# A change to a kernel

A Trainium2 kernel in Tile for eight cores. Each change is traced through the code before it is run; then its result is given, and at the end why.

## The inputs

From the reference program:

~~~python
D_MODEL = 1024
BATCH = 1
SEQ = 256
DEPTH = 1
HEAD_DIM = 64
ROPE_THETA = 10000.0
NORM_EPS = 1e-6
NEG = -1e30
NSA_HEADS = 12
NSA_KV_GROUPS = 3
NSA_HPG = NSA_HEADS // NSA_KV_GROUPS
CMP_BLOCK = 32
CMP_STRIDE = 16
CMP_HIDDEN = 256
SLC_BLOCK = 64
SLC_TOPK = 16
WIN_SIZE = 512
SLC_Q_BLOCK = 64
WIN_Q_BLOCK = 128
DIL_PAIRS = ((128, 1), (512, 4), (2048, 16))
DIL_GROUPS = len(DIL_PAIRS)
DIL_HPG = 4
DIL_HEADS = DIL_GROUPS * DIL_HPG
DIL_NKEYS = max(w // d + 1 for w, d in DIL_PAIRS)
DIL_Q_BLOCK = 128
D_FF = 4 * D_MODEL
Q_A_COLS = NSA_HEADS * HEAD_DIM
KV_A_COLS = NSA_KV_GROUPS * HEAD_DIM
GATE_A_COLS = 3 * NSA_HEADS
QKV_B_COLS = DIL_HEADS * HEAD_DIM
IN_SIZES = (Q_A_COLS, KV_A_COLS, KV_A_COLS, KV_A_COLS, KV_A_COLS, KV_A_COLS, KV_A_COLS,
            GATE_A_COLS, QKV_B_COLS, QKV_B_COLS, QKV_B_COLS, D_MODEL, D_MODEL)
IN_COLS = sum(IN_SIZES)
SPLIT_POINTS = tuple(int(c) for c in np.cumsum(IN_SIZES)[:-1])
_drawn_inputs = setup_float32
def setup_float32(seed: int = 0) -> dict:
    key = jax.random.key(0)
    ks = jax.random.split(key, 21)
    L = DEPTH
    def nrm(k, shape, scale):
        return scale * jax.random.normal(k, shape, jnp.float32)
    def gain(k, n):
        return 1.0 + 0.02 * jax.random.normal(k, (L, n), jnp.float32)
    return {
        "x": jax.random.normal(ks[0], (BATCH, SEQ, D_MODEL), jnp.float32),
        "norm1_g": gain(ks[1], D_MODEL),
        "w_in": nrm(ks[2], (L, D_MODEL, IN_COLS), D_MODEL ** -0.5),
        "q_norm_a": gain(ks[3], HEAD_DIM),
        "k_norm_cmp": gain(ks[4], HEAD_DIM),
        "k_norm_slc": gain(ks[5], HEAD_DIM),
        "k_norm_win": gain(ks[6], HEAD_DIM),
        "cmp_k_pos": nrm(ks[7], (L, CMP_BLOCK, HEAD_DIM), 0.2),
        "cmp_k_w1": nrm(ks[8], (L, CMP_BLOCK * HEAD_DIM, CMP_HIDDEN), (CMP_BLOCK * HEAD_DIM) ** -0.5),
        "cmp_k_w2": nrm(ks[9], (L, CMP_HIDDEN, HEAD_DIM), CMP_HIDDEN ** -0.5),
        "cmp_v_pos": nrm(ks[10], (L, CMP_BLOCK, HEAD_DIM), 0.2),
        "cmp_v_w1": nrm(ks[11], (L, CMP_BLOCK * HEAD_DIM, CMP_HIDDEN), (CMP_BLOCK * HEAD_DIM) ** -0.5),
        "cmp_v_w2": nrm(ks[12], (L, CMP_HIDDEN, HEAD_DIM), CMP_HIDDEN ** -0.5),
        "q_norm_b": gain(ks[13], HEAD_DIM),
        "k_norm_b": gain(ks[14], HEAD_DIM),
        "w_o_a": nrm(ks[15], (L, Q_A_COLS, D_MODEL), Q_A_COLS ** -0.5),
        "w_o_b": nrm(ks[16], (L, DIL_HPG * HEAD_DIM, D_MODEL), (DIL_HPG * HEAD_DIM) ** -0.5),
        "w_out": nrm(ks[17], (L, D_MODEL, D_MODEL), D_MODEL ** -0.5),
        "norm2_g": gain(ks[18], D_MODEL),
        "w_up": nrm(ks[19], (L, D_MODEL, D_FF), D_MODEL ** -0.5),
        "w_down": nrm(ks[20], (L, D_FF, D_MODEL), D_FF ** -0.5),
    }
def setup_float32(seed=0):
    import zlib
    import numpy as np
    out = dict(_drawn_inputs(seed))
    spreads = {}
    factors = {'norm1_g': 8.0,
     'q_norm_a': 8.0,
     'k_norm_cmp': 21.825,
     'k_norm_slc': 8.0,
     'k_norm_win': 8.0,
     'cmp_k_pos': 4.916,
     'q_norm_b': 8.0,
     'k_norm_b': 8.0,
     'norm2_g': 9.471,
     'cmp_v_pos': 6.636}
    for name, (base, spread) in spreads.items():
        noise = np.random.default_rng([zlib.crc32(name.encode()), seed]).standard_normal(out[name].shape)
        drawn = base * np.exp(spread * noise) if base else spread * noise
        out[name] = __import__('jax').numpy.asarray(drawn.astype(out[name].dtype))
    for name, factor in factors.items():
        out[name] = (out[name] * factor).astype(out[name].dtype)
    return out
def setup_inputs():
    return {k: jnp.asarray(v).astype(jnp.bfloat16) for k, v in setup_float32(0).items()}
~~~

## The kernel

This version passes the check below. Parts that the changes do not touch are left out, as marked.

~~~python
import numpy as np
import ml_dtypes
import concourse.bass as bass
from concourse import mybir
BF = mybir.dt.bfloat16
F16 = mybir.dt.float16
F32 = mybir.dt.float32
ALU = mybir.AluOpType
ACTF = mybir.ActivationFunctionType
AX = mybir.AxisListType
EPS = 1e-6
NEG = -1e30
# ... lines 13 to 24 left out
T_E = 1024
T_CM = T_E + 128
# ... lines 27 to 29 left out
def _tables():
    bf = ml_dtypes.bfloat16
    half = 32
    inv = 10000.0 ** (-np.arange(half, dtype=np.float64) / half)
    tok = np.arange(128)[:, None] + 128 * np.arange(2)[None, :]
    ang = tok[:, :, None] * inv
    cos, sin = np.cos(ang), np.sin(ang)
    t16 = np.zeros((128, 128 + 256), np.float16)
    t16[:, 0:128] = np.eye(128)
    cs = np.stack([np.concatenate([cos, cos], -1), np.concatenate([-sin, sin], -1)], 1)
    t16[:, 128:] = cs.reshape(128, 256)
    idb = np.eye(128).astype(bf)
    cend = 16 * np.arange(15) + 31
    angc = np.tile(cend, 3)[:, None] * inv
    tc32 = np.zeros((45, 132), np.float32)
    tc32[:, 0:64] = 8 * np.concatenate([np.cos(angc), np.cos(angc)], -1)
# ... lines 46 to 52 stand in the diff
        qt = 128 * (t // 16) + 16 * c + t % 16
        d = qt[:, None] - keys[None, :]
        masks = [d >= 0, (d >= 0) & (d <= 128), (d >= 0) & (d % 4 == 0), (d >= 0) & (d % 16 == 0)]
        for i, m in enumerate(masks):
# ... lines 57 to 65 stand in the diff
        gb[qt < 31, :, 0] = NEG
        t32[c, :, T_GB:T_GB + 9] = gb.reshape(32, 9)
    return t16, idb, tc32, t32.astype(bf), sel.astype(bf)
def kernel(tc, ins, outs):
    nc = tc.nc
    x = ins["x"][0]
    out = outs[0][0]
    w_in = ins["w_in"][0].rearrange("(k p) c -> p k c", p=128)
    t16_np, idb_np, tc32_np, t32_np, sel_np = _tables()
    t16_d = nc.inline_tensor(t16_np, name="t16_d")
    idb_d = nc.inline_tensor(idb_np, name="idb_d")
    tc32_d = nc.inline_tensor(tc32_np, name="tc32_d")
# ... lines 78 to 80 left out
    with tc.sbuf_pool(name="sb", bufs=1) as sb, tc.psum_pool(name="ps", bufs=1) as pp:
        def st(shape, dt, name):
            return sb.tile(shape, dt, name=name, tag=name)
        def pw(shape, dt, name):
            return pp.tile(shape, dt, name=name, tag="w", bufs=4)
        def pt(shape, dt, name):
            return pp.tile(shape, dt, name=name, tag="t", bufs=2)
        def pg(shape, dt, name):
            return pp.tile(shape, dt, name=name, tag="g", bufs=1)
        def pc(shape, dt, name):
            return pp.tile(shape, dt, name=name, tag="c", bufs=1)
        idb = st([128, 128], BF, "idb")
        x_sb = st([128, 2, 1024], BF, "x_sb")
        wv = st([128, 8, 256], BF, "wv")
        wk = st([128, 8, 256], BF, "wk")
        wq = st([128, 8, 256], BF, "wq")
        w1 = st([64, 2, 32, 32], BF, "w1")
# ... lines 98 to 107 stand in the diff
        wg = st([128, 8, 36], BF, "wg")
        wga = st([128, 8, 256], BF, "wga")
# ... lines 110 to 112 left out
        wout = st([128, 8, 128], BF, "wout")
        wup = st([128, 8, 512], BF, "wup")
        wdn = st([128, 4, 1024], BF, "wdn")
        vall = st([128, 8, 390], F16, "vall")
        kall = st([128, 8, 3, 128], F16, "kall")
        qz = st([128, 2, 8, 96], F16, "qz")
        gall = st([64, 8, 45], F16, "gall")
        yall = [st([128, 8, 128], BF, f"yall{i}") for i in range(2)]
# ... lines 121 to 127 stand in the diff
        zb = st([128, 512], BF, "zb")
        epsb = st([128, 1], F32, "epsb")
        eps64 = st([128, 1], F32, "eps64")
        vs = st([128, 3, 2, 65], F16, "vs")
        vall5 = vall[:].rearrange("p r (i b d) -> p r i b d", i=3, b=2)
# ... lines 133 to 139 stand in the diff
        nc.vector.memset(zb[:], 0.0)
# ... lines 141 to 155 stand in the diff
                v = base_lo + e * 192 + (pid // 4) * (base_hi - base_lo)
                v = v + (pid // 5 + pid // 6 + pid // 7) * (step_hi - 192)
                if fix7:
                    v = v - (pid // 7) * fix7
# ... lines 160 to 170 stand in the diff
            nc.vector.memset(vs[:, :, :, 64:65], 1.0)
            nc.vector.memset(w2b[:], 0.0)
            def warm(n):
                wps = pw([128, 512], F32, "wps")
                for _ in range(n):
                    nc.tensor.matmul(wps[:], zb[:, 0:128], zb[:], start=True, stop=True)
            def hold(ap):
# ... lines 178 to 183 stand in the diff
            xTs = []
            for b in range(2):
                xT = pt([128, 8, 128], BF, "xT")
                for k in range(8):
                    nc.tensor.transpose(xT[:, k, :], x_sb[:, b, 128 * k:128 * k + 128], idb[:])
                xTs.append(xT)
                if b == 0:
# ... lines 191 to 211 stand in the diff
                for k in range(8):
                    nc.tensor.matmul(psc[:, 128 * b:128 * b + 128], wkc[:, k, :], hT[:, k, 128 * b:128 * b + 128], start=k == 0, stop=k == 7)
            def proj(ps, w, b):
                for k in range(8):
                    nc.tensor.matmul(ps[b][:], hT[:, k, 128 * b:128 * b + 128], w[:, k, 0:192], start=k == 0, stop=k == 7)
            def project(w, name):
                ps = [pw([128, 192], F32, f"{name}{b}") for b in range(2)]
                for b in range(2):
# ... lines 220 to 231 stand in the diff
            Ct = st([128, 2, 2, 64], F16, "Ct")
            Stt = st([128, 2, 2, 64], F16, "Stt")
            def tables(j):
                nc.gpsimd.tensor_tensor(Ct[:, j], cosT, gsb[:, j:j + 1, :].broadcast_to([128, 2, 64]), ALU.mult)
# ... lines 236 to 248 stand in the diff
                    nc.scalar.activation(self.raw[:, b], self.ps[b][:].rearrange("p (i d) -> p i d", i=3), ACTF.Copy, scale=rr[:, b:b + 1])
                def squares(self, b):
# ... lines 251 to 258 stand in the diff
                    raw = self.raw
                    nc.vector.tensor_tensor(ta[:], raw[:, b], Ct[:, j, b:b + 1, :].broadcast_to([128, 3, 64]), ALU.mult)
                    nc.vector.tensor_tensor(tb[:, :, 0:32], raw[:, b, :, 32:64], Stt[:, j, b:b + 1, 0:32].broadcast_to([128, 3, 32]), ALU.mult)
                    nc.vector.tensor_tensor(tb[:, :, 32:64], raw[:, b, :, 0:32], Stt[:, j, b:b + 1, 32:64].broadcast_to([128, 3, 32]), ALU.mult)
                    self.t[b] = (ta, tb)
                def join(self, b):
                    ta, tb = self.t[b]
# ... lines 266 to 275 stand in the diff
            K.squares(1)
            K.norms()
            K.rotate(1, 0)
            K.rotate(1, 1)
# ... lines 280 to 290 stand in the diff
            for b in range(2):
                nc.gpsimd.tensor_tensor(
                    hTo[:, :, b, :], hT[:].rearrange("p k (b t) -> p k b t", b=2)[:, :, b, bass.ds(pidg * 16, 16)],
                    rbo[:, b:b + 1, :].broadcast_to([128, 8, 16]), ALU.mult)
            K.join(1)
            kn = st([128, 3, 2, 64], F16, "kn")
            for b in range(2):
                K.scale(kn, b)
            psq = project(wq, "psq")
            kTp = pt([128, 3, 128], F16, "kTp")
# ... lines 301 to 303 left out
            kT = st([128, 3, 128], F16, "kT")
            Q = Heads(psq, "q")
            Q.evac(0)
            Q.squares(0)
            Q.evac(1)
# ... lines 309 to 319 stand in the diff
                Q.scale(qn, b)
            for b in range(2):
                nc.scalar.activation(vs[:, :, b, 0:64], psv[b][:].rearrange("p (i d) -> p i d", i=3), ACTF.Copy, scale=rr[:, b:b + 1])
            E32 = t32[:, T_E:T_E + 128]
# ... lines 324 to 330 stand in the diff
                    for e in range(2):
                        nc.tensor.transpose(qTp[64 * e:64 * e + 64, i, b, :], qn[:, i, b, :], id16)
            qT = st([128, 8, 3, 2, 16], F16, "qT")
            for i in range(3):
                eng = nc.vector.tensor_copy if i != 1 else nc.scalar.copy
                eng(qT[:, :, i].rearrange("p s b t -> p b s t"), qTp[:, i].rearrange("p b (s t) -> p b s t", s=8))
            for hf in range(2):
                cc.remote_dma_broadcast_einops(
                    qz[64 * hf:64 * hf + 64, hf], qT[64 * hf:64 * hf + 64].rearrange("p s i b t -> p (s i b t)"),
                    remote_sem=sq, rearrange="R p (S f) -> S p R f")
            cc.remote_dma_broadcast_einops(vall[:], vs[:].rearrange("p i b d -> p (i b d)"), remote_sem=sv, repeat="R p f -> S p R f")
# ... lines 342 to 349 stand in the diff
            hps = pc([64, 4, 15], F32, "hps")
            for t in range(32):
                for kv in (1, 0):
# ... lines 353 to 358 stand in the diff
            z = st([64, 45], F32, "z")
            nc.scalar.activation(z[:], hf2[:, 0:45], ACTF.Identity, bias=hb[:])
# ... lines 361 to 363 left out
            nc.vector.tensor_tensor(z2[:], zc[:], zc[:], ALU.mult)
            nc.vector.tensor_scalar(z2[:], z2[:], 0.044715, 1.0, ALU.mult, ALU.add)
            nc.vector.tensor_tensor(z2[:], z2[:], zc[:], ALU.mult)
            thz = st([64, 45], F32, "thz")
            nc.scalar.activation(thz[:], z2[:], ACTF.Exp, scale=-2 * 0.7978845608028654)
            nc.scalar.activation(thz[:], thz[:], ACTF.Ln, bias=1.0)
            nc.scalar.activation(thz[:], thz[:], ACTF.Exp, scale=-1.0)
            ge = st([64, 45], F16, "ge")
            nc.vector.tensor_tensor(ge[:], z[:], thz[:], ALU.mult)
            cc.remote_dma_broadcast_einops(gall[:], ge[:], remote_sem=sg, repeat="R p f -> S p R f")
            hold(wga[0:1, 0, 128:129])
            nc.sync.dma_start(out=wga[:, :, 128:256], in_=w_in[:, :, bass.ds(5284 + pid * 128, 128)])
            nc.sync.dma_start(out=wga[:, :, 0:128], in_=w_in[:, :, bass.ds(4260 + pid * 128, 128)])
            woa = ins["w_o_a"][0]
# ... lines 378 to 381 left out
                )
# ... lines 383 to 388 stand in the diff
            nc.gpsimd.tensor_tensor(Sc[:, 0:32], tcc[:, 64:96], kncb[:, 32:64], ALU.mult)
            nc.gpsimd.tensor_tensor(Sc[:, 32:64], tcc[:, 96:128], kncb[:, 0:32], ALU.mult)
            P = st([128, 9, 256], BF, "P")
            PT = st([128, 9, 2, 128], BF, "PT")
            nm = st([128, 9], F32, "nm")
            nmp = st([128, 2], F32, "nmp")
            qf = qz[:].rearrange("p b r f -> p b (r f)")
            cc.wait_inc(sk, 16, acquire=[kall[:]])
            cc.wait_inc(sq, 32, acquire=[qz[:]])
            SD = []
            for half in range(2):
                n = 2 - half
                S = pw([128, n, 256], F32, "SD")
                nc.tensor.matmul(S[:], E32, t32[:, 256 + 512 * half:256 + 512 * half + 256 * n].rearrange("p (n k) -> p n k", n=n),
# ... lines 403 to 412 left out
            def score(g):
                S = pw([128, 2, 256], F32, "S")
                nc.tensor.matmul(S[:], E32, t32[:, 0:256].unsqueeze(1).broadcast_to([32, 2, 256]), start=True, stop=False, skip_group_check=True)
                for b in range(2):
                    for kd in range(2):
                        nc.tensor.matmul(S[:, kd, 128 * b:128 * b + 128], qf[:, b, 128 * g:128 * g + 128], kall[:, 4 + kd, g, :],
                                         start=False, stop=b == 1 and kd == 1, skip_group_check=True)
                SN.append(S)
            def top(g):
                nc.vector.tensor_reduce(nm[:, 2 * g:2 * g + 2], SN[g][:], AX.X, ALU.max, negate=True)
            def expo(g, kd):
                u = 2 * g + kd
                nc.scalar.activation(P[:, u, :], SN[g][:, kd, :], ACTF.Exp, bias=nm[:, u:u + 1])
            def turn(u0, n):
                pT = pt([128, n, 2, 128], BF, "pT")
                for u in range(n):
                    for b in range(2):
                        nc.tensor.transpose(pT[:, u, b, :], P[:, u0 + u, 128 * b:128 * b + 128], idb[:])
                return pT
            def unturn(eng, u0, n, pT):
                eng(PT[:, u0:u0 + n], pT[:])
            def values(g):
                O = pw([128, 2, 65], F32, "O")
                for kd in range(2):
                    for b in range(2):
                        nc.tensor.matmul(O[:, kd, :], PT[:, 2 * g + kd, b, :], vall5[:, 4 + kd, g, b, :],
                                         start=kd == 0 and b == 0, stop=b == 1, skip_group_check=True)
                return O
            def weights(g, O):
                nc.vector.scalar_tensor_tensor(cf[:, g, :], thn3[:, g, 1:3], 1.0, O[:, :, 64], ALU.add, ALU.mult)
                nc.vector.reciprocal(cf[:, g, :], cf[:, g, :])
# ... lines 444 to 462 stand in the diff
            rdd = st([128, 1], F32, "rdd")
            ssc = st([45, 1], F32, "ssc")
            rsc = st([45, 1], F32, "rsc")
            kcr = st([45, 128], F32, "kcr")
            ka = st([45, 64], F32, "ka")
            kb = st([45, 64], F32, "kb")
            kcn = st([45, 64], F16, "kcn")
            vcb = st([45, 3, 64], BF, "vcb")
            kcTs = st([64, 45], F16, "kcTs")
# ... lines 472 to 474 left out
            cfc = st([128, 3], F32, "cfc")
# ... lines 476 to 480 left out
            gz = st([128, 2, 256], F32, "gz")
            tha = st([128, 2, 256], F32, "tha")
            score(0)
            score(1)
            for half in range(2):
                nc.vector.tensor_reduce(nmp[:, half:half + 1], SD[half][:].rearrange("p n k -> p (n k)"), AX.X, ALU.max, negate=True)
            nc.vector.tensor_tensor(nm[:, 6:7], nmp[:, 0:1], nmp[:, 1:2], ALU.min)
            for half in range(2):
# ... lines 489 to 508 stand in the diff
                for k in range(8):
                    nc.tensor.matmul(
                        gns[32 * h:32 * h + 32, :].rearrange("p (g j) -> p g j", g=3),
# ... lines 512 to 538 stand in the diff
            Od = pw([128, 65], F32, "Od")
            for h in range(4):
                for gp in range(3):
                    for b in range(2):
# ... lines 543 to 569 stand in the diff
            combine(1, O1)
            pcT = pt([45, 128], BF, "pcT")
            nc.tensor.transpose(pcT[:], Pc[:].rearrange("p g c -> p (g c)"), idb[:])
            nc.scalar.copy(PcT[:], pcT[:])
            weights(2, O2)
            combine(2, O2)
# ... lines 576 to 581 stand in the diff
                nc.tensor.transpose(yTp[:], y[:, 2 * pr:2 * pr + 2].rearrange("p i d -> p (i d)"), idb[:])
                if pr == 0:
                    nc.scalar.copy(yT[:, pr], yTp[:])
                else:
                    nc.vector.tensor_copy(yT[:, pr], yTp[:])
# ... lines 587 to 602 stand in the diff
            xTo = st([128, 256], F32, "xTo")
            g2f = st([128, 1], F32, "g2f")
            xTg = st([128, 256], F32, "xTg")
            nc.scalar.copy(xTo[:], xoT[:])
            nc.scalar.copy(g2f[:], g2[:])
            nc.scalar.activation(xTg[:], xTo[:], ACTF.Copy, scale=g2f[:])
            warm(2)
# ... lines 610 to 616 left out
            cc.wait_inc(sy[0], 16, acquire=[yall[0][:]])
# ... lines 618 to 620 left out
            cc.wait_inc(sy[1], 16, acquire=[yall[1][:]])
            for b in range(2):
# ... lines 623 to 631 left out
                cc.remote_dma_broadcast_einops(mall[b][:], mT[:, b], remote_sem=sm[b], repeat="R p f -> S p R f")
# ... lines 633 to 635 left out
            for b in range(2):
                bt = slice(128 * b, 128 * b + 128)
                cc.wait_inc(sm[b], 16, acquire=[mall[b][:]])
# ... lines 639 to 641 left out
                nc.vector.scalar_tensor_tensor(x2g[:, b], psX[:], g2f[:], xTg[:, bt], ALU.mult, ALU.add)
                cc.remote_dma_broadcast_einops(h2all[b][:], x2g[:, b], remote_sem=sh[b], repeat="R p f -> S p R f")
                nc.vector.tensor_tensor(x2s[:, b], psX[:], xTo[:, bt], ALU.add)
            for b in range(2):
                cc.remote_dma_broadcast_einops(x2o[b][:], x2s[:, b], remote_sem=sx[b], rearrange="R p (S f) -> S p R f")
            hold(wdn[0:1, 0, 0:1])
            nc.sync.dma_start(out=wdn[:], in_=wdnv)
            bsp = pc([128, 128], F32, "bsp")
            E2 = t32[:, T_E2:T_E2 + 128]
            nc.tensor.matmul(bsp[:], E2, E2, start=True, stop=True)
            bs = st([128, 128], F32, "bs")
            nc.scalar.copy(bs[:], bsp[:])
            warm(4)
# ... lines 655 to 661 stand in the diff
                    cc.wait_inc(sx[b], 16, acquire=[x2o[b][:]])
                    nc.tensor.transpose(x2t[:, b, :], x2o[b][:].rearrange("p n t -> p (n t)"), idb[:])
                nc.vector.tensor_copy(x2k[:], x2t[:])
                for b in range(2):
                    nc.scalar.activation(junk[:, 0:128], x2k[:, b], ACTF.Square, accum_out=ss2[:, b:b + 1])
            def residual_end():
                sp2 = pc([128, 2], F32, "sp2")
                nc.tensor.matmul(sp2[:], bs[:], ss2[:], start=True, stop=True)
                nc.vector.tensor_scalar(r2[:], sp2[:], 1.0 / 1024, EPS, ALU.mult, ALU.add)
                nc.vector.reciprocal(r2[:], r2[:])
            uT = st([128, 4, 256], BF, "uT")
            for b in range(2):
                bt = slice(128 * b, 128 * b + 128)
                cc.wait_inc(sh[b], 16, acquire=[h2all[b][:]])
                for mp in range(2):
                    psU = pw([128, 2, 128], F32, "psU")
                    for mm in range(2):
                        m = 2 * mp + mm
                        for k in range(8):
                            nc.tensor.matmul(psU[:, mm, :], wup[:, k, 128 * m:128 * m + 128], h2all[b][:, k, :], start=k == 0, stop=k == 7)
# ... lines 682 to 710 stand in the diff
~~~

## The check

Each version is built for the chip and then run in the instruction-level simulator with its race detector on. The run must end, and the outputs must be finite and agree with the reference within bounds. A version can fail by a data race, a semaphore race, a deadlock, NaN or inf, wrong values, a read of memory that it has not written, or a refusal by the build. The simulator fills memory that was never written with NaN and refuses most reads of bytes that still belong to an earlier tile. Tile gives a tile its slot at its first write; tiles of one tag take their slots in the order in which the code first writes them, while other ready work may be reordered; a deadlock over slots is found when the kernel is built.

## Change 1, to the kernel above

~~~diff
--- before.py
+++ after.py
@@ -46,7 +46,7 @@
     tc32[:, 64:128] = 8 * np.concatenate([-np.sin(angc), np.sin(angc)], -1)
     tc32[:, 128:131] = 1.0 * (np.arange(45)[:, None] // 15 == np.arange(3)[None, :])
     t32 = np.zeros((8, 32, T_W), np.float32)
-    sel = np.zeros((8, 5, 256), np.float32)
+    sel = np.zeros((8, 3, 256), np.float32)
     keys = np.arange(256)
     for c in range(8):
         t = np.arange(32)
@@ -57,9 +57,9 @@
             t32[c, :, 256 * i:256 * i + 256] = np.where(m, 0.0, NEG)
         t32[c, :, T_E:T_E + 128] = np.tile(np.eye(32), (1, 4))
         t32[c, 0:16, T_E2:T_E2 + 128] = np.tile(np.eye(16), (1, 8))
-        sel[c, 0 if c < 4 else 1, 0:128] = 1.0
-        kt = 4 if c < 4 else (2 if c == 4 else 3)
-        sel[c, kt, 128:256] = 8.0
+        sel[c, 0 if c < 4 else 1, 0:128] = 0.125
+        kt = 2 if c < 4 else (0 if c == 4 else 1)
+        sel[c, kt, 128:256] = 1.0
         cm = np.where(cend[None, :] <= qt[:, None], 0.0, NEG)
         t32[c, :, T_CM:T_CM + 45] = np.tile(cm, (1, 3))
         gb = np.zeros((32, 3, 3), np.float32)
@@ -98,10 +98,10 @@
         wkc = st([128, 8, 64], BF, "wkc")
         t16 = st([128, 384], F16, "t16")
         t32 = st([32, T_W], BF, "t32")
-        selt = st([5, 256], BF, "selt")
+        selt = st([3, 256], BF, "selt")
         tcc = st([45, 132], F32, "tcc")
         g1r = st([8, 128], BF, "g1r")
-        gains = st([5, 64], BF, "gains")
+        gains = [st([2, 64], BF, "gainq"), st([3, 64], BF, "gaink")]
         kncb = st([45, 64], BF, "kncb")
         pos = st([32, 2, 64], BF, "pos")
         w2b = st([64, 8, 128], BF, "w2b")
@@ -121,7 +121,7 @@
         mall = [st([128, 8, 128], BF, f"mall{i}") for i in range(2)]
         h2all = [st([128, 8, 128], BF, f"h2all{i}") for i in range(2)]
         x2o = [st([128, 8, 16], BF, f"x2o{i}") for i in range(2)]
-        rs = [st([128, 8, 128], BF, f"rs{i}") for i in range(2)]
+        rs = [st([128, 8, w], BF, f"rs{i}") for i, w in enumerate((128, 64, 64))]
         gath = [st([128, 8, 128], BF, f"gath{i}") for i in range(2)]
         kcall = st([64, 8, 256], F16, "kcall")
         ones = st([128, 128], F16, "ones")
@@ -133,7 +133,7 @@
         cmgr = tc.collective(
             replica_groups=[list(range(8))],
             shared_outs=[kcall[:], vall[:], kall[:], qz[:], gall[:]] + [t[:] for l in (yall, mall, h2all, x2o, rs, gath) for t in l],
-            sems=17,
+            sems=19,
         )
         order = tc.manual_schedule(engines={ET.PE, ET.Activation, ET.DVE, ET.Pool, ET.SP})
         order.__enter__()
@@ -141,15 +141,16 @@
         nc.vector.memset(qz[:], 0.0)
         nc.scalar.dma_start(out=x_sb[:, 0], in_=x[0:128, :])
         nc.scalar.dma_start(out=idb[:], in_=idb_d[:, :])
+        nc.scalar.dma_start(out=x_sb[:, 1], in_=x[128:256, :])
         nc.scalar.dma_start(out=g1r[:], in_=ins["norm1_g"][0].rearrange("(k p) -> k p", p=128))
-        nc.scalar.dma_start(out=x_sb[:, 1], in_=x[128:256, :])
         nc.scalar.preload_act_table_set("natural_log_exp_and_others")
-        for i, n in enumerate(["q_norm_a", "q_norm_b", "k_norm_slc", "k_norm_win", "k_norm_b"]):
-            nc.gpsimd.dma_start(out=gains[i:i + 1, :], in_=ins[n][:, :])
+        for j, i, n in ((1, 0, "k_norm_slc"), (1, 1, "k_norm_win"), (1, 2, "k_norm_b"), (0, 0, "q_norm_a"), (0, 1, "q_norm_b")):
+            nc.gpsimd.dma_start(out=gains[j][i:i + 1, :], in_=ins[n][:, :])
         pid = nc.sync.partition_id()
         with cmgr as cc:
             sc_, sv, sk, sq, sg, *rest = cc.sems
-            sy, sm, sh, sx, sr, sf = (rest[2 * i:2 * i + 2] for i in range(6))
+            sy, sm, sh, sx = (rest[2 * i:2 * i + 2] for i in range(4))
+            sr, sf = rest[8:11], rest[11:14]
             pidg = nc.gpsimd.partition_id()
             def win(base_lo, base_hi, step_hi, fix7):
                 e = pid % 4
@@ -160,11 +161,17 @@
                 return nc.s_assert_within(v, 0, 6052, skip_runtime_bounds_check_because="the index is in range(8)")
             nc.sync.dma_start(out=selt[:], in_=sel_d[bass.ds(pid, 1), :, :].rearrange("o t c -> (o t) c"))
             nc.sync.dma_start(out=wk[:], in_=w_in[:, :, bass.ds(win(2724, 1152, 384, 0), 256)])
+            nc.sync.dma_start(out=t16[:], in_=t16_d[:, :])
             nc.sync.dma_start(out=wkc[:], in_=w_in[:, :, bass.ds(768 + 64 * pid - 64 * (pid // 4), 64)])
-            nc.sync.dma_start(out=t16[:], in_=t16_d[:, :])
             nc.sync.dma_start(out=wq[:], in_=w_in[:, :, bass.ds(win(0, 1956, 192, 0), 256)])
             nc.sync.dma_start(out=t32[:], in_=t32_d[bass.ds(pid, 1), :, :].rearrange("o t c -> (o t) c"))
+            nc.sync.dma_start(out=kncb[:], in_=ins["k_norm_cmp"][0:1, :].broadcast_to([45, 64]))
+            nc.sync.dma_start(out=tcc[:], in_=tc32_d[:, :])
             nc.sync.dma_start(out=wv[:], in_=w_in[:, :, bass.ds(win(3492, 1344, 384, 0), 256)])
+            nc.sync.dma_start(out=pos[:, 0, :], in_=ins["cmp_k_pos"][0])
+            nc.sync.dma_start(out=pos[:, 1, :], in_=ins["cmp_v_pos"][0])
+            for kv, n in ((1, "cmp_v_w1"), (0, "cmp_k_w1")):
+                nc.sync.dma_start(out=w1[:, kv], in_=ins[n][0].rearrange("(t d) h -> d t h", d=64))
             nc.vector.memset(epsb[:], EPS)
             nc.vector.memset(eps64[:], 64 * EPS)
             nc.vector.memset(ones[:], 1.0)
@@ -178,6 +185,11 @@
                 nc.gpsimd.memset(ap, 0.0)
             warm(6)
             g1T = st([128, 8], F32, "g1T")
+            gsb = st([128, 2, 64], F32, "gsb")
+            def gains_of(j):
+                gps = pc([128, 64], F32, "gps")
+                nc.tensor.matmul(gps[:], selt[0:2 + j, 128 * j:128 * j + 128], gains[j][:], start=True, stop=True)
+                return gps
             hT = st([128, 8, 256], F16, "hT")
             ssx = st([128, 2], F32, "ssx")
             junk = st([128, 1024], BF, "junk")
@@ -191,21 +203,18 @@
                     g1ps = pc([128, 8], BF, "g1ps")
                     nc.tensor.transpose(g1ps[:], g1r[:], idb[0:8, 0:8])
                     nc.vector.tensor_copy(g1T[:], g1ps[:])
+                gpk = gains_of(1)
                 nc.scalar.activation(junk[:], x_sb[:, b, :], ACTF.Square, accum_out=ssx[:, b:b + 1])
+                if b == 0:
+                    nc.scalar.copy(gsb[:, 1], gpk[:])
                 for hh in range(2):
                     nc.vector.tensor_tensor(hT[:, 4 * hh:4 * hh + 4, 128 * b:128 * b + 128], xT[:, 4 * hh:4 * hh + 4],
                                             g1T[:, 4 * hh:4 * hh + 4].unsqueeze(2).broadcast_to([128, 4, 128]), ALU.mult)
             rr = st([128, 2], F32, "rr")
+            rb = st([128, 256], F32, "rb")
             dgr = st([128, 2, 128], F16, "dgr")
-            gsb = st([128, 2, 64], F32, "gsb")
-            gps = pc([128, 2, 64], F32, "gps")
-            for j in range(2):
-                nc.tensor.matmul(gps[:, j, :], selt[:, 128 * j:128 * j + 128], gains[:], start=True, stop=True)
             nc.scalar.activation(rr[:], ssx[:], ACTF.Ln, scale=1.0 / 1024, bias=epsb[:])
             nc.scalar.activation(rr[:], rr[:], ACTF.Exp, scale=-0.5)
-            nc.scalar.copy(gsb[:], gps[:])
-            for b in range(2):
-                nc.scalar.activation(dgr[:, b, :], idb[:], ACTF.Copy, scale=rr[:, b:b + 1])
             psc = pw([64, 256], F32, "psc")
             psk = [pw([128, 192], F32, f"psk{b}") for b in range(2)]
             def proj_c(b):
@@ -220,12 +229,8 @@
                     proj(ps, w, b)
                 return ps
             proj(psk, wk, 0)
+            gpq = gains_of(0)
             proj(psk, wk, 1)
-            rbp = pg([128, 2, 128], F32, "rbp")
-            for b in range(2):
-                nc.tensor.matmul(rbp[:, b, :], ones[:], dgr[:, b, :], start=True, stop=True)
-            proj_c(0)
-            proj_c(1)
             cosT = t16[:, 128:256].rearrange("p (b d) -> p b d", b=2)
             sinT = t16[:, 256:384].rearrange("p (b d) -> p b d", b=2)
             id16 = t16[:, 0:128]
@@ -236,13 +241,13 @@
                 nc.gpsimd.tensor_tensor(Stt[:, j, :, 0:32], sinT[:, :, 0:32], gsb[:, j:j + 1, 32:64].broadcast_to([128, 2, 32]), ALU.mult)
                 nc.gpsimd.tensor_tensor(Stt[:, j, :, 32:64], sinT[:, :, 32:64], gsb[:, j:j + 1, 0:32].broadcast_to([128, 2, 32]), ALU.mult)
             tables(1)
-            tables(0)
             class Heads:
                 def __init__(self, ps, nm):
                     self.ps, self.nm = ps, nm
                     self.raw = st([128, 2, 3, 64], F16, f"raw{nm}")
                     self.ssq = st([128, 2, 3], F32, f"ssq{nm}")
-                    self.rsd = st([128, 2, 3], F32, f"rsd{nm}")
+                    self.lns = st([128, 2, 3], F32, f"lns{nm}")
+                    self.rsd = st([128, 2, 3], F16, f"rsd{nm}")
                     self.sqr = st([128, 3, 64], F16, f"sqr{nm}")
                     self.t = [None, None]
                 def evac(self, b):
@@ -251,8 +256,8 @@
                     for i in range(3):
                         nc.scalar.activation(junk[:, 64 * i:64 * i + 64], self.raw[:, b, i, :], ACTF.Square, accum_out=self.ssq[:, b, i:i + 1])
                 def norms(self):
-                    nc.scalar.activation(self.rsd[:], self.ssq[:], ACTF.Ln, bias=eps64[:])
-                    nc.scalar.activation(self.rsd[:], self.rsd[:], ACTF.Exp, scale=-0.5)
+                    nc.scalar.activation(self.lns[:], self.ssq[:], ACTF.Ln, scale=1.0 / 64, bias=epsb[:])
+                    nc.scalar.activation(self.rsd[:], self.lns[:], ACTF.Exp, scale=-0.5)
                 def rotate(self, j, b):
                     ta = st([128, 3, 64], F16, f"ta{self.nm}{b}")
                     tb = st([128, 3, 64], F16, f"tb{self.nm}{b}")
@@ -266,10 +271,18 @@
                     nc.vector.tensor_tensor(ta[:], ta[:], tb[:], ALU.add)
                 def scale(self, out, b):
                     nc.vector.tensor_tensor(out[:, :, b, :], self.t[b][0][:], self.rsd[:, b, :].unsqueeze(2).broadcast_to([128, 3, 64]), ALU.mult)
-            rb = st([128, 256], F32, "rb")
             kcs = st([64, 256], F16, "kcs")
             K = Heads(psk, "k")
             K.evac(0)
+            nc.scalar.copy(gsb[:, 0], gpq[:])
+            tables(0)
+            for b in range(2):
+                nc.scalar.activation(dgr[:, b, :], idb[:], ACTF.Copy, scale=rr[:, b:b + 1])
+            rbp = pg([128, 2, 128], F32, "rbp")
+            for b in range(2):
+                nc.tensor.matmul(rbp[:, b, :], ones[:], dgr[:, b, :], start=True, stop=True)
+            proj_c(0)
+            proj_c(1)
             K.squares(0)
             K.evac(1)
             nc.scalar.copy(rb[:], rbp[:].rearrange("p b t -> p (b t)"))
@@ -280,11 +293,6 @@
             K.join(0)
             nc.vector.tensor_tensor(kcs[:], psc[:], rb[0:64, :], ALU.mult)
             cc.remote_dma_broadcast_einops(kcall[:], kcs[:], remote_sem=sc_, repeat="R p f -> S p R f")
-            hold(pos[0:1, 0, 0:1])
-            nc.sync.dma_start(out=pos[:, 0, :], in_=ins["cmp_k_pos"][0])
-            nc.sync.dma_start(out=pos[:, 1, :], in_=ins["cmp_v_pos"][0])
-            for kv, n in ((1, "cmp_v_w1"), (0, "cmp_k_w1")):
-                nc.sync.dma_start(out=w1[:, kv], in_=ins[n][0].rearrange("(t d) h -> d t h", d=64))
             hTo = st([128, 8, 2, 16], F16, "hTo")
             rbo = st([128, 2, 16], F32, "rbo")
             nc.gpsimd.tensor_copy(rbo[:], rb[:].rearrange("p (b t) -> p b t", b=2)[:, :, bass.ds(pidg * 16, 16)])
@@ -309,11 +317,11 @@
             Q.rotate(0, 0)
             nc.vector.tensor_copy(kT[:], kTp[:])
             cc.remote_dma_broadcast_einops(kall[:], kT[:], remote_sem=sk, repeat="R p i k -> S p R i k")
-            nc.vector.tensor_tensor(Q.sqr[:], Q.raw[:, 1], Q.raw[:, 1], ALU.mult)
+            nc.gpsimd.tensor_tensor(Q.sqr[:], Q.raw[:, 1], Q.raw[:, 1], ALU.mult)
+            Q.rotate(0, 1)
             Q.join(0)
             nc.vector.tensor_reduce(Q.ssq[:, 1, :], Q.sqr[:], AX.X, ALU.add)
             Q.norms()
-            Q.rotate(0, 1)
             Q.join(1)
             qn = st([128, 3, 2, 64], F16, "qn")
             for b in range(2):
@@ -324,7 +332,6 @@
             pop = pc([64, 2, 32], BF, "pop")
             for kv in range(2):
                 nc.tensor.transpose(pop[:, kv], pos[:, kv], idb[0:32, 0:32])
-            warm(2)
             qTp = pt([128, 3, 2, 128], F16, "qTp")
             for b in range(2):
                 for i in range(3):
@@ -342,8 +349,6 @@
             hold(w2b[0:1, 0, 0:1])
             nc.sync.dma_start(out=w2b[0:32, :, 0:64], in_=ins["cmp_k_w2"][0].rearrange("(r h) d -> h r d", h=32))
             nc.sync.dma_start(out=w2b[32:64, :, 64:128], in_=ins["cmp_v_w2"][0].rearrange("(r h) d -> h r d", h=32))
-            nc.sync.dma_start(out=kncb[:], in_=ins["k_norm_cmp"][0:1, :].broadcast_to([45, 64]))
-            nc.sync.dma_start(out=tcc[:], in_=tc32_d[:, :])
             nc.sync.dma_start(out=wg[:], in_=w_in[:, :, 1920:1956])
             cc.wait_inc(sc_, 16, acquire=[kcall[:]])
             nc.scalar.copy(kcall[:].rearrange("p (kv s) t -> p kv s t", kv=2)[:, :, 3, 0:32], pop[:])
@@ -353,6 +358,7 @@
                     nc.tensor.matmul(
                         hps[32 * kv:32 * kv + 32], w1[:, kv, t, :],
                         kcall[:, 4 * kv:4 * kv + 4, t:t + 225:16], start=t == 0, stop=t == 31, skip_group_check=True)
+            warm(3)
             hf2 = hps[:].rearrange("p g c -> p (g c)")
             hb = st([64, 1], F32, "hb")
             nc.scalar.copy(hb[:], hf2[:, 45:46])
@@ -383,6 +389,7 @@
             nc.sync.dma_start(out=wo[64:128, 1], in_=ins["w_o_b"][0].rearrange("(h d) c -> d h c", d=64))
             nc.sync.dma_start(out=xo[:], in_=x.rearrange("(b p) d -> p b d", p=128)[:, :, bass.ds(pid * 128, 128)])
             nc.sync.dma_start(out=g2[:], in_=ins["norm2_g"].rearrange("o p -> p o"))
+            nc.sync.dma_start(out=wout[:], in_=ins["w_out"][0].rearrange("(k p) c -> p k c", p=128))
             Cc = st([45, 64], F32, "Cc")
             Sc = st([45, 64], F32, "Sc")
             nc.gpsimd.tensor_tensor(Cc[:], tcc[:, 0:64], kncb[:], ALU.mult)
@@ -444,19 +451,6 @@
             def combine(g, O):
                 nc.scalar.activation(owa[:, g, :], O[:, 0, 0:64], ACTF.Copy, scale=cf[:, g, 0:1])
                 nc.vector.scalar_tensor_tensor(ow[:, g, :], O[:, 1, 0:64], cf[:, g, 1:2], owa[:, g, :], ALU.mult, ALU.add)
-            def gate_psum(m):
-                gtp = pg([128, 256], F32, "gtp")
-                for k in range(8):
-                    nc.tensor.matmul(gtp[:], wga[:, k, 128 * m:128 * m + 128], hT[:, k, :], start=k == 0, stop=k == 7)
-                nc.vector.tensor_tensor(gz[:, m], gtp[:], rb[:], ALU.mult)
-                nc.gpsimd.tensor_single_scalar(gz[:, m], gz[:, m], -40.0, ALU.max)
-            def gate_step(m, i):
-                if i == 0:
-                    nc.scalar.activation(tha[:, m], gz[:, m], ACTF.Exp, scale=-1.0)
-                elif i == 1:
-                    nc.scalar.activation(tha[:, m], tha[:, m], ACTF.Ln, bias=1.0)
-                else:
-                    nc.scalar.activation(tha[:, m], tha[:, m], ACTF.Exp, scale=-1.0)
             thn = st([128, 9], F32, "thn")
             thn3 = thn[:].rearrange("p (g j) -> p g j", g=3)
             y = st([128, 4, 64], BF, "y")
@@ -489,20 +483,30 @@
                 n = 2 - half
                 nc.scalar.activation(P[:, 6 + 2 * half:6 + 2 * half + n, :], SD[half][:], ACTF.Exp, bias=nm[:, 6:7])
             top(0)
-            top(1)
-            score(2)
-            expo(0, 0)
-            expo(0, 1)
-            td0 = turn(6, 2)
-            td1 = turn(8, 1)
-            top(2)
-            unturn(nc.vector.tensor_copy, 6, 2, td0)
-            unturn(nc.vector.tensor_copy, 8, 1, td1)
-            t0 = turn(0, 2)
             cc.wait_inc(sg, 16, acquire=[gall[:]])
             cps = pc([45, 128], F32, "cps")
             for R in range(8):
                 nc.tensor.matmul(cps[:], gall[:, R, :], w2b[:, R, :], start=R == 0, stop=R == 7)
+            score(2)
+            td0 = turn(6, 2)
+            td1 = turn(8, 1)
+            top(1)
+            nc.scalar.copy(kcr[:], cps[:])
+            expo(0, 0)
+            nc.scalar.activation(junk[0:45, 0:64], kcr[:, 0:64], ACTF.Square, accum_out=ssc[:])
+            expo(0, 1)
+            nc.scalar.activation(rsc[:], ssc[:], ACTF.Ln, bias=eps64[0:45, :])
+            nc.scalar.activation(rsc[:], rsc[:], ACTF.Exp, scale=-0.5)
+            nc.gpsimd.tensor_tensor(vcb[:], kcr[:, 64:128].unsqueeze(1).broadcast_to([45, 3, 64]),
+                                    tcc[:, 128:131].unsqueeze(2).broadcast_to([45, 3, 64]), ALU.mult)
+            unturn(nc.vector.tensor_copy, 6, 2, td0)
+            nc.vector.tensor_tensor(ka[:], kcr[:, 0:64], Cc[:], ALU.mult)
+            nc.vector.tensor_tensor(kb[:, 0:32], kcr[:, 32:64], Sc[:, 0:32], ALU.mult)
+            nc.vector.tensor_tensor(kb[:, 32:64], kcr[:, 0:32], Sc[:, 32:64], ALU.mult)
+            unturn(nc.vector.tensor_copy, 8, 1, td1)
+            nc.vector.tensor_tensor(ka[:], ka[:], kb[:], ALU.add)
+            top(2)
+            nc.vector.tensor_scalar(kcn[:], ka[:], rsc[:], None, ALU.mult)
             gns = pg([128, 9], F32, "gns")
             nc.tensor.matmul(gns[:], E32, t32[:, T_GB:T_GB + 9], start=True, stop=False, skip_group_check=True)
             for h in range(4):
@@ -512,27 +516,21 @@
                         hTo[:, k].rearrange("p b t -> p (b t)"),
                         wg[:, k, :].rearrange("p (g h j) -> p g h j", g=3, h=4)[:, :, h, :],
                         start=False, stop=k == 7, skip_group_check=True)
-            unturn(nc.vector.tensor_copy, 0, 2, t0)
+            t0 = turn(0, 2)
             expo(1, 0)
-            nc.scalar.copy(kcr[:], cps[:])
-            nc.scalar.activation(junk[0:45, 0:64], kcr[:, 0:64], ACTF.Square, accum_out=ssc[:])
-            expo(1, 1)
-            nc.scalar.activation(rsc[:], ssc[:], ACTF.Ln, bias=eps64[0:45, :])
-            nc.scalar.activation(rsc[:], rsc[:], ACTF.Exp, scale=-0.5)
-            nc.vector.tensor_tensor(ka[:], kcr[:, 0:64], Cc[:], ALU.mult)
-            nc.vector.tensor_tensor(kb[:, 0:32], kcr[:, 32:64], Sc[:, 0:32], ALU.mult)
-            nc.vector.tensor_tensor(kb[:, 32:64], kcr[:, 0:32], Sc[:, 32:64], ALU.mult)
-            nc.vector.tensor_single_scalar(thn[:], gns[:], -85.0, ALU.max)
-            nc.vector.tensor_tensor(ka[:], ka[:], kb[:], ALU.add)
-            nc.vector.tensor_scalar(kcn[:], ka[:], rsc[:], None, ALU.mult)
-            nc.gpsimd.tensor_tensor(vcb[:], kcr[:, 64:128].unsqueeze(1).broadcast_to([45, 3, 64]),
-                                    tcc[:, 128:131].unsqueeze(2).broadcast_to([45, 3, 64]), ALU.mult)
-            expo(2, 0)
-            t1 = turn(2, 2)
-            unturn(nc.vector.tensor_copy, 2, 2, t1)
             kcTp = pc([64, 45], F16, "kcTp")
             nc.tensor.transpose(kcTp[:], kcn[:], id16[0:45, 0:45])
+            expo(1, 1)
             nc.scalar.copy(kcTs[:], kcTp[:])
+            Sp = pc([128, 45], F32, "Sp")
+            nc.tensor.matmul(Sp[:], E32, t32[:, T_CM:T_CM + 45], start=True, stop=False, skip_group_check=True)
+            for g in range(3):
+                nc.tensor.matmul(Sp[:, 15 * g:15 * g + 15], qf[0:64, 0, 128 * g:128 * g + 128], kcTs[:, 15 * g:15 * g + 15],
+                                 start=False, stop=g == 2, skip_group_check=True)
+            Sp3 = Sp[:].rearrange("p (g c) -> p g c", g=3)
+            expo(2, 0)
+            nc.vector.tensor_single_scalar(thn[:], gns[:], -85.0, ALU.max)
+            unturn(nc.vector.tensor_copy, 0, 2, t0)
             expo(2, 1)
             nc.scalar.activation(thn[:], thn[:], ACTF.Exp, scale=-1.0)
             cc.wait_inc(sv, 16, acquire=[vall[:]])
@@ -543,27 +541,22 @@
                         hd = 4 * gp + h
                         nc.tensor.matmul(Od[32 * h:32 * h + 32, :], PT[:, 6 + gp, b, 32 * h:32 * h + 32], vall5[:, hd // 3, hd % 3, b, :],
                                          start=gp == 0 and b == 0, stop=gp == 2 and b == 1)
-            Sp = pc([128, 45], F32, "Sp")
-            nc.tensor.matmul(Sp[:], E32, t32[:, T_CM:T_CM + 45], start=True, stop=False, skip_group_check=True)
-            for g in range(3):
-                nc.tensor.matmul(Sp[:, 15 * g:15 * g + 15], qf[0:64, 0, 128 * g:128 * g + 128], kcTs[:, 15 * g:15 * g + 15],
-                                 start=False, stop=g == 2, skip_group_check=True)
-            Sp3 = Sp[:].rearrange("p (g c) -> p g c", g=3)
+            t1 = turn(2, 2)
             O0 = values(0)
-            t2 = turn(4, 2)
             nc.vector.tensor_reduce(nmc[:], Sp3, AX.X, ALU.max, negate=True)
             nc.vector.reciprocal(rdd[:], Od[:, 64:65])
             nc.vector.tensor_tensor(sc[:], Sp3, nmc[:].unsqueeze(2).broadcast_to([128, 3, 15]), ALU.add)
             nc.scalar.activation(sc[:], sc[:], ACTF.Exp)
+            unturn(nc.vector.tensor_copy, 2, 2, t1)
             nc.scalar.activation(y[:, 3], Od[:, 0:64], ACTF.Copy, scale=rdd[:])
+            t2 = turn(4, 2)
             O1 = values(1)
-            gate_psum(1)
-            unturn(nc.vector.tensor_copy, 4, 2, t2)
             nc.vector.tensor_reduce(dnc[:], sc[:], AX.X, ALU.add)
             weights(0, O0)
             nc.vector.scalar_tensor_tensor(cfc[:], thn3[:, :, 0], 1.0, dnc[:], ALU.add, ALU.mult)
+            unturn(nc.vector.tensor_copy, 4, 2, t2)
+            nc.vector.reciprocal(cfc[:], cfc[:])
             weights(1, O1)
-            nc.vector.reciprocal(cfc[:], cfc[:])
             nc.vector.tensor_tensor(Pc[:], sc[:], cfc[:].unsqueeze(2).broadcast_to([128, 3, 15]), ALU.mult)
             O2 = values(2)
             combine(0, O0)
@@ -576,6 +569,10 @@
             Oc = pc([128, 3, 64], F32, "Oc")
             nc.tensor.matmul(Oc[:], PcT[:], vcb[:], start=True, stop=True)
             nc.vector.tensor_tensor(y[:, 0:3], Oc[:], ow[:], ALU.add)
+            gtp = pg([128, 2, 256], F32, "gtp")
+            def gate_psum(m):
+                for k in range(8):
+                    nc.tensor.matmul(gtp[:, m], wga[:, k, 128 * m:128 * m + 128], hT[:, k, :], start=k == 0, stop=k == 7)
             yT = st([128, 2, 128], BF, "yT")
             def send_y(pr):
                 yTp = pt([128, 128], BF, "yTp")
@@ -587,16 +584,17 @@
                 cc.remote_dma_broadcast_einops(yall[pr][:], yT[:, pr], remote_sem=sy[pr], repeat="R p f -> S p R f")
             send_y(0)
             send_y(1)
-            hold(wout[0:1, 0, 0:1])
-            nc.sync.dma_start(out=wout[:], in_=ins["w_out"][0].rearrange("(k p) c -> p k c", p=128))
+            gate_psum(1)
+            gate_psum(0)
+            hold(wup[0:1, 0, 0:1])
             wupv = ins["w_up"][0].rearrange("(k p) c -> p k c", p=128)
             wdnv = ins["w_down"][0].rearrange("(k p) c -> p k c", p=128)
             nc.sync.dma_start(out=wup[:, 0:4], in_=wupv[:, 0:4])
-            for i in range(3):
-                gate_step(1, i)
-            gate_psum(0)
-            for i in range(3):
-                gate_step(0, i)
+            nc.vector.tensor_tensor(gz[:], gtp[:], rb[:].unsqueeze(1).broadcast_to([128, 2, 256]), ALU.mult)
+            nc.vector.tensor_single_scalar(gz[:], gz[:], -40.0, ALU.max)
+            nc.scalar.activation(tha[:], gz[:], ACTF.Exp, scale=-1.0)
+            nc.scalar.activation(tha[:], tha[:], ACTF.Ln, bias=1.0)
+            nc.scalar.activation(tha[:], tha[:], ACTF.Exp, scale=-1.0)
             xoT = pt([128, 256], BF, "xoT")
             for b in range(2):
                 nc.tensor.transpose(xoT[:, 128 * b:128 * b + 128], xo[:, b, :], idb[:])
@@ -655,7 +653,6 @@
             x2k = st([128, 2, 128], F32, "x2k")
             r2 = st([128, 2], F32, "r2")
             ss2 = st([128, 2], F32, "ss2")
-            fin = st([128, 2, 128], BF, "fin")
             def residual():
                 x2t = pt([128, 2, 128], BF, "x2t")
                 for b in range(2):
@@ -682,29 +679,42 @@
                     rl = sb.tile([128, 2, 128], F32, name="rl", tag="rl", bufs=2)
                     nc.scalar.activation(rl[:], psU[:], ACTF.Relu)
                     nc.vector.tensor_tensor(uT[:, 2 * mp:2 * mp + 2, bt], psU[:], rl[:], ALU.mult)
-            def down(b):
-                part = st([128, 1024], BF, f"part{b}")
-                for n in range(2):
-                    psD = pw([128, 512], F32, "psD")
+            parts = ((0, 0, 128), (1, 0, 64), (1, 64, 64))
+            def down(i):
+                b, c0, w = parts[i]
+                part = st([128, 8, w], BF, f"part{i}")
+                for n in range(0, 8, 512 // w):
+                    nn = 512 // w
+                    psD = pw([128, nn, w], F32, "psD")
                     for m in range(4):
-                        nc.tensor.matmul(psD[:], uT[:, m, 128 * b:128 * b + 128], wdn[:, m, 512 * n:512 * n + 512], start=m == 0, stop=m == 3)
-                    nc.vector.tensor_copy(part[:, 512 * n:512 * n + 256], psD[:, 0:256])
-                    nc.scalar.copy(part[:, 512 * n + 256:512 * n + 512], psD[:, 256:512])
-                cc.remote_dma_broadcast_einops(rs[b][:], part[:], remote_sem=sr[b], rearrange="R (S t) (n c) -> S (n t) R c", sizes={"S": 8, "n": 8})
-            def finish(b):
-                cc.wait_inc(sr[b], 16, acquire=[rs[b][:]])
-                psF = pw([128, 128], F32, "psF")
+                        nc.tensor.matmul(psD[:], uT[:, m, 128 * b:128 * b + 128],
+                                         wdn[:, m, :].rearrange("p (n c) -> p n c", c=128)[:, n:n + nn, c0:c0 + w], start=m == 0, stop=m == 3)
+                    h = nn // 2
+                    nc.vector.tensor_copy(part[:, n:n + h], psD[:, 0:h])
+                    nc.scalar.copy(part[:, n + h:n + nn], psD[:, h:nn])
+                cc.remote_dma_broadcast_einops(rs[i][:], part[:].rearrange("p n c -> p (n c)"), remote_sem=sr[i],
+                                               rearrange="R (S t) (n c) -> S (n t) R c", sizes={"S": 8, "n": 8})
+            def finish(i):
+                b, c0, w = parts[i]
+                cc.wait_inc(sr[i], 16, acquire=[rs[i][:]])
+                psF = pw([128, w], F32, "psF")
                 for R in range(8):
-                    nc.tensor.matmul(psF[:], idb[:], rs[b][:, R, :], start=R == 0, stop=R == 7)
-                nc.vector.scalar_tensor_tensor(fin[:, b], psF[:], r2[:, b:b + 1], x2k[:, b], ALU.mult, ALU.add)
-                cc.remote_dma_broadcast_einops(gath[b][:], fin[:, b], remote_sem=sf[b], repeat="R (n t) c -> S (R t) n c", sizes={"n": 8})
+                    nc.tensor.matmul(psF[:], idb[:], rs[i][:, R, :], start=R == 0, stop=R == 7)
+                fin = st([128, w], BF, f"fin{i}")
+                nc.vector.scalar_tensor_tensor(fin[:], psF[:], r2[:, b:b + 1], x2k[:, b, c0:c0 + w], ALU.mult, ALU.add)
+                cc.remote_dma_broadcast_einops(gath[b][:, :, c0:c0 + w], fin[:], remote_sem=sf[i],
+                                               repeat="R (n t) c -> S (R t) n c", sizes={"n": 8})
+            down(0)
             residual()
-            down(0)
+            down(1)
             residual_end()
-            down(1)
+            down(2)
             finish(0)
             finish(1)
-            for b in range(2):
-                cc.wait_inc(sf[b], 16, acquire=[gath[b][:]])
-                (nc.sync if b == 0 else nc.scalar).dma_start(out=out[128 * b:128 * b + 128, :], in_=gath[b][:].rearrange("p n c -> p (n c)"))
+            finish(2)
+            cc.wait_inc(sf[0], 16, acquire=[gath[0][:]])
+            nc.sync.dma_start(out=out[0:128, :], in_=gath[0][:].rearrange("p n c -> p (n c)"))
+            for i in (1, 2):
+                cc.wait_inc(sf[i], 16, acquire=[gath[1][:, :, parts[i][1]:parts[i][1] + 64]])
+            nc.scalar.dma_start(out=out[128:256, :], in_=gath[1][:].rearrange("p n c -> p (n c)"))
         order.__exit__(None, None, None)
~~~

### Trace

1. The diff, hunk by hunk.
   - `sel` goes from 5 to 3 rows, with new values and row numbers. `selt` becomes [3,256] and `gains` splits into [2,64] and [3,64].
   - `rs` becomes three tiles of widths 128, 64, 64, and `sems` goes from 17 to 19.
   - DMA orders change. `kncb`, `tcc`, `pos`, `w1` and `wout` load earlier, and the holds on `pos` and `wout` go.
   - `gains_of` (tag "c") is called in the block loop and between the `psk` projections. `gsb`, `rb`, `dgr`, `rbp` and `proj_c` move.
   - `Heads` gains `lns`, `rsd` turns F16, and the norm scale changes.
   - `Q.sqr` moves to Pool, `Q.rotate(0, 1)` moves up, and `warm` calls shift.
   - The attention order changes on PE, ACT, DVE and Pool. The gates use one `gtp` [128,2,256] in tag "g".
   - `down`/`finish` run in three parts. `fin` is a tile per part, and `gath[1]` is sent in two column halves.

2. Selection rows. For c=0 the q row is 0 (`q_norm_a`) and the k row is `kt`=2. `gains[1]` rows are slc, win, k_norm_b, so row 2 is the old row 4. c=4 gives q row 1 and k row 0 (slc); c=7 gives k row 1 (win). All three match the old table. `selt[0:2 + j, ...]` has 2 rows against `gains[0]` and 3 against `gains[1]`, and all five rows are filled by the Pool DMAs.

3. Is the scale preserved? Formerly the factor was (ssq+64·EPS)^-0.5, which is 1/8 of (ssq/64+EPS)^-0.5. `norms` now uses `scale=1.0 / 64, bias=epsb[:]`, so `rsd` grows eightfold. The selectors shrink eightfold: 1→0.125 for q, 8→1 for k. The products agree. With gains near 8, raw heads are around 8 and `rsd` around 1/8, well inside F16. `lns` holds the logarithm in F32, so the exponent is not rounded first.

4. Tag "c", one slot. Order of first writes: `g1ps`, `gps` (b=0), `gps` (b=1), `gps` for `gpq`, `pop`.
   - The call sits outside `if b == 0`, so b=1 makes a tile that nobody reads. Does it block? It needs the b=0 tile freed by `nc.scalar.copy(gsb[:, 1], gpk[:])`, which waits only on the b=0 Square and the matmul.
   - The unread tile ends with its own PE write, as `wps` does.
   - `gpq` is written between the two `proj` calls and read after `K.evac(0)`, which needs only `psk[0]`. `pop` follows later. No cycle.

5. Early queue order.
   - ACT: `rr`, `K.evac(0)`, `gsb[:, 0]`, `dgr`, squares, `K.evac(1)`, `rb`.
   - PE: `psk0`, `gpq`, `psk1`, `rbp`, `psc`.
   - `rbp` waits for `dgr`; `dgr` waits for nothing after `gpq`; `rb` waits for `rbp`. Tag "w" first writes stay `psk0`, `psk1`, `psc`.
   - `tables(1)` reads `gsb[:, 1]` and `tables(0)` reads `gsb[:, 0]`, each after its own copy.

6. `nc.gpsimd.tensor_tensor(Q.sqr[:], Q.raw[:, 1], Q.raw[:, 1], ALU.mult)`: is it legal on Pool? All operands are SBUF F16. The ban on Pool touching PSUM, which the Trainium skill's "PSUM — Partial Sum Buffer" gives, is not met. The DVE reduce of `Q.sqr` is a tracked read, and `Q.rotate(0, 1)` needs only `raw` and `Ct[:, 0]`.

7. Loads without holds. `hold` is a Pool memset that delays a DMA. `pos`, `w1`, `kncb`, `tcc` and `wout` are `st` tiles with names of their own, filled whole before PE or Pool reads them. `hold(wup[0:1, 0, 0:1])` comes before the DMA that covers that byte, a tracked write after write.

8. Attention: can the in-order queues lock?
   - Tag "w": SD0, SD1, S0, S1 fill four slots. S2 takes SD0's after its exp, Od takes SD1's, O0 takes S0's (`top(0)`, `expo(0, *)`), O1 takes S1's, O2 takes S2's.
   - PE: `cps`, S2, td0, td1, gns, t0, kcTp, Sp, Od, t1, O0, t2, O1, O2.
   - DVE: top(0), top(1), td0 out, ka/kb, td1 out, top(2), kcn, thn, t0 out, nmc, rdd, sc, t1 out, dnc, weights 0, t2 out, weights 1.
   - ACT: SD exps, kcr, expo 00, Square, expo 01, rsc, expo 10, 11, kcTs, expo 20, 21, thn, sc, y3.

9. Each wait in step 8.
   - S2 needs the SD exps, which need `nm` column 6, ahead of all else on DVE.
   - `ka` needs `kcr`, which needs `cps`, issued before td0. `kcn` needs `rsc`, which follows expo 01 and so, of the tops, needs only `top(0)`.
   - t0 takes td0's slot, and `kcTp` takes the slot `cps` leaves after the `kcr` copy. `Sp` needs the `kcTs` copy after expo 11, which needs `top(1)`.
   - t1 takes td1's slot. O0 needs PT 0–1 from t0's copy, which DVE performs before it waits on `Sp`. t2 takes t0's slot.
   - O1 needs t1's copy; that copy follows `nmc` and the `sc` add, which wait on `Sp`, and `rdd`, which waits on Od, both issued before t1 on PE.
   - O2 needs t2's copy, after `weights(0, O0)`; O0 is issued before t2, and `thn` and `sc` come from ACT with no wait on O2. No cycle in any of these.

10. `vcb` on Pool reads `kcr` and `tcc`, both written earlier. `Sp` stays in "c" until the `nmc` and `sc` reads, and `Oc` is written later.

11. `gtp`: 2·256·4 = 2048 bytes, one bank. Does `gate_psum(0)` destroy half 1? Its first matmul clears the written-bits of the bank, and the skill's PSUM page says only bits are cleared, not data. Group 1 has already issued k=7, and matmuls complete in order. So half 1 survives. The DVE multiply has one PSUM input and `rb` broadcast from SBUF. Slot "g" comes from `gns`, read by the `thn` max earlier. Clamping at -40 keeps the exponential finite.

12. Semaphores: 5 + 8 + 3 + 3 = 19; `rest` holds 14, and `rest[8:11]`, `rest[11:14]` take the last six. Each `sr[i]` and `sf[i]` has one send per core and one wait of 16, so can increments of parts 1 and 2 mix? No: they have separate semaphores.

13. `down`.
   - i=0: w=128, nn=4, n=0 and 4, `psD` [128,4,128] is 2 KiB, h=2.
   - i=1 and i=2: w=64, nn=8, n=0 only, `psD` [128,8,64] is 2 KiB, h=4. The moving view is `[:, 0:8, 0:64]`, then `[:, 0:8, 64:128]`, so every column is formed once.
   - `part` flattens to [128,512]; with S=8, n=8 the rearrangement gives t=16, c=64 and matches `rs[i]` [128,8,64].

14. `finish`. Rows are (n t) and columns c0 to c0+w in feature block n. `x2k[:, b, c0:c0 + w]` has the same row and column meaning, since it is `x2o` transposed from (n t). `r2` is set in `residual_end()`, before `finish(0)`. `fin0`, `fin1`, `fin2` and `part0`–`part2` are separate tiles, so no send source is overwritten.

15. `gath[1][:, :, c0:c0 + w]` is a strided destination. Dim 0 stays (R t), as the SBUF rule on partitions requires, and 64-element rows lie inside each 128-element row. The halves are disjoint. Both `sf` waits acquire their own half, and the last DMA reads all of `gath[1]` after them. `qz[64 * hf:64 * hf + 64, hf]` likewise names a slice of a shared tile.

16. Tail order. `down(0)` precedes `residual()`; PE then waits for `sx`, whose sends every core issued before its up-projection. `x2t` uses "t" and `sp2` uses "c", both with free slots. `rs` and `part` total the same bytes per partition as before, so growth is small.

17. No fault follows from the printed lines. The riskiest new access is the half-width write into `gath[1]`, closed by the loop `for i in (1, 2): cc.wait_inc(sf[i], 16, ...)` ahead of the output DMA. The remaining doubt is how the collective helper and the race detector treat interleaved halves. The forecast is a pass.

Verdict before the run: it passes the check (chance of passing: 81 in 100).

### Result

The version passed the check.

## Why change 1 passed

A near version read memory that it had not written, or went out of bounds:

~~~text
concourse.bass_interp.WorkerFailure: Worker process crashed during simulation: 1 (exit code 1), 2 (exit code 1), 3 (exit code 1), 4 (exit code 1), 5 (exit code 1), 6 (exit code 1), 7 (exit code 1), 8 (exit code 1)
Worker 1 raised RuntimeError: Attempt to read data for sbuf tensor dgr_233 (id: 61) accessed memory that's uninitialized
(The other workers' errors are in this exception's `raised`, and on stderr.)
~~~

From that version to this one:

~~~diff
--- before.py
+++ after.py
@@ -232,9 +232,4 @@
             gpq = gains_of(0)
             proj(psk, wk, 1)
-            rbp = pg([128, 2, 128], F32, "rbp")
-            for b in range(2):
-                nc.tensor.matmul(rbp[:, b, :], ones[:], dgr[:, b, :], start=True, stop=True)
-            proj_c(0)
-            proj_c(1)
             cosT = t16[:, 128:256].rearrange("p (b d) -> p b d", b=2)
             sinT = t16[:, 256:384].rearrange("p (b d) -> p b d", b=2)
@@ -247,5 +242,4 @@
                 nc.gpsimd.tensor_tensor(Stt[:, j, :, 32:64], sinT[:, :, 32:64], gsb[:, j:j + 1, 0:32].broadcast_to([128, 2, 32]), ALU.mult)
             tables(1)
-            tables(0)
             class Heads:
                 def __init__(self, ps, nm):
@@ -282,6 +276,12 @@
             K.evac(0)
             nc.scalar.copy(gsb[:, 0], gpq[:])
+            tables(0)
             for b in range(2):
                 nc.scalar.activation(dgr[:, b, :], idb[:], ACTF.Copy, scale=rr[:, b:b + 1])
+            rbp = pg([128, 2, 128], F32, "rbp")
+            for b in range(2):
+                nc.tensor.matmul(rbp[:, b, :], ones[:], dgr[:, b, :], start=True, stop=True)
+            proj_c(0)
+            proj_c(1)
             K.squares(0)
             K.evac(1)
~~~

The weakest place is the moved chain `rr` to `dgr` to `rbp`. Under manual scheduling the code's order stands, and of the writes to its buffer a read depends only on those traced before it. Here the Copy into `dgr[:, b, :]` comes after `nc.scalar.copy(gsb[:, 0], gpq[:])`. The matmuls `nc.tensor.matmul(rbp[:, b, :], ones[:], dgr[:, b, :], ...)` follow it, so PE waits on ACT.

The near version already had the `dgr` writes in their late place after `K.evac(0)`, but kept the `rbp` matmuls straight after `proj(psk, wk, 1)`. At that line nothing had written `dgr`, so no wait could be formed. The message agrees: `dgr_233` was read while uninitialized, and the only printed readers of `dgr` are the `rbp` matmuls.

`tables(0)` stood equally early there, reading `gsb[:, 0]` ahead of its copy. That is the same defect on Pool, though the message does not name it; that alone was not run.

In the earlier passing kernel the `dgr` loop and `nc.scalar.copy(gsb[:], gps[:])` both preceded their readers. The rule, write before first read in traced order, comes from the code and the checker's message.

On a chip. No chip run of this version is shown, and a pass in the simulator leaves that open.

The trace in hindsight. The forecast was right. Step 5 decided the place where the near version broke: "`rbp` waits for `dgr`" and "each after its own copy" hold, because the writes are traced first. It did not spell out that this wait exists only through that order, and step 17 named the `gath[1]` halves as the riskiest access instead. Recounted: 5 + 8 + 3 + 3 = 19 semaphores, 2·256·4 = 2048 bytes for `gtp`, and `psD` at 2048 bytes for both widths. Two "needs only" claims are too narrow: in step 4 `K.evac(0)` also reads `rr`, and in step 6 `Q.rotate(0, 1)` also reads `Stt[:, 0]`. Both are written earlier in traced order, so the conclusions of those steps stand. The pass settles the doubt about interleaved halves in `gath[1]` for the simulator only.

To carry over. When a producer is moved later in a manually scheduled Tile kernel, find every reader of its buffer and check that the write is still traced before the first read, since a read traced first gets no wait on it.
